# A change to a kernel

A Trainium2 kernel in Tile. Each change is traced through the code before it is run; then its result is given, and at the end why.

## The inputs

From the reference program:

~~~python
D_MODEL = 1024
BATCH = 1
SEQ = 2048
DEPTH = 1
DEC_BATCH = 8
DEC_SEQ = 1
PAST_LEN = 512
PAGE_SIZE = 128
D_MIX = D_MODEL
D_ATT = D_MIX // 2
D_CHK = D_MIX - D_ATT
HEAD_DIM = 64
N_HEADS = D_ATT // HEAD_DIM
CHUNK = 128
CH_GROUP = 128
N_GROUPS = D_CHK // CH_GROUP
Q_BLOCK = 128
EPS = 1e-6
SCALE = HEAD_DIM ** -0.5
SPLIT_IDX = (D_ATT, 2 * D_ATT, 3 * D_ATT, 3 * D_ATT + N_HEADS, 4 * D_ATT + N_HEADS,
             4 * D_ATT + N_HEADS + D_CHK, 4 * D_ATT + N_HEADS + 2 * D_CHK)
D_IN = 4 * D_ATT + N_HEADS + 3 * D_CHK
kernel_name = 'hymba_fox_chunk_gmlp_decode_step'
_drawn_inputs = setup_inputs
def setup_inputs(seed: int = 0) -> dict:
    key = jax.random.key(seed)
    ks = jax.random.split(key, 16)
    f32 = jnp.float32
    n_pages = PAST_LEN // PAGE_SIZE
    n_used = DEC_BATCH * n_pages
    n_phys = n_used + (n_used + 3) // 4
    nrm = jax.random.normal
    x_prompt = nrm(ks[0], (BATCH, SEQ, D_MODEL), f32)
    x_sample = nrm(ks[1], (DEC_BATCH, DEC_SEQ, D_MODEL), f32)
    cache_k = nrm(ks[2], (DEPTH, n_phys, PAGE_SIZE, N_HEADS, HEAD_DIM), f32)
    cache_v = nrm(ks[3], (DEPTH, n_phys, PAGE_SIZE, N_HEADS, HEAD_DIM), f32)
    cache_logf = jax.nn.log_sigmoid(3.0 + nrm(ks[4], (DEPTH, n_phys, PAGE_SIZE, N_HEADS), f32))
    page_table = jax.random.permutation(ks[5], n_phys)[:n_used].reshape(DEC_BATCH, n_pages).astype(jnp.int32)
    g_norm = 1.0 + 0.02 * nrm(ks[6], (DEPTH, D_MODEL), f32)
    w_in = nrm(ks[7], (DEPTH, D_MODEL, D_IN), f32) * D_MODEL ** -0.5
    b_f = 3.0 + 0.5 * nrm(ks[8], (DEPTH, N_HEADS), f32)
    g_q = 1.0 + 0.02 * nrm(ks[9], (DEPTH, HEAD_DIM), f32)
    g_k = 1.0 + 0.02 * nrm(ks[10], (DEPTH, HEAD_DIM), f32)
    g_v = 1.0 + 0.02 * nrm(ks[11], (DEPTH, D_CHK), f32)
    w_s = nrm(ks[12], (DEPTH, N_GROUPS, CHUNK, CHUNK), f32) * CHUNK ** -0.5
    b_s = 1.0 + 0.1 * nrm(ks[13], (DEPTH, N_GROUPS, CHUNK), f32)
    w_out = nrm(ks[14], (DEPTH, D_MIX, D_MODEL), f32) * D_MIX ** -0.5
    return {'x_prompt': x_prompt, 'x_sample': x_sample, 'cache_k': cache_k, 'cache_v': cache_v,
            'cache_logf': cache_logf, 'page_table': page_table, 'g_norm': g_norm, 'w_in': w_in,
            'b_f': b_f, 'g_q': g_q, 'g_k': g_k, 'g_v': g_v, 'w_s': w_s, 'b_s': b_s, 'w_out': w_out}
def setup_inputs(seed=0):
    import zlib
    import numpy as np
    out = dict(_drawn_inputs(seed))
    spreads = {}
    factors = {'cache_logf': 3.08, 'g_norm': 2.721, 'g_q': 25.047, 'g_v': 7.463}
    for name, (base, spread) in spreads.items():
        noise = np.random.default_rng([zlib.crc32(name.encode()), seed]).standard_normal(out[name].shape)
        drawn = base * np.exp(spread * noise) if base else spread * noise
        out[name] = __import__('jax').numpy.asarray(drawn.astype(out[name].dtype))
    for name, factor in factors.items():
        out[name] = (out[name] * factor).astype(out[name].dtype)
    return out
~~~

## The kernel

This version passes the check below. Parts that the changes do not touch are left out, as marked.

~~~python
from contextlib import ExitStack
import concourse.bass as bass
import concourse.tile as tile
from concourse import bass_utils, mybir
from concourse.masks import make_identity
from concourse._compat import with_exitstack
F32 = mybir.dt.float32
F32R = mybir.dt.float32r
BF16 = mybir.dt.bfloat16
I32 = mybir.dt.int32
AF = mybir.ActivationFunctionType
ALU = mybir.AluOpType
AX = mybir.AxisListType
PSUM = bass.MemoryType.PSUM
DRAM = bass.MemoryType.DRAM
P = 128
SEQ = 2048
D = 1024
KT = D // P
NT = SEQ // P
NH = 8
HD = 64
NG = 4
EPS = 1e-6
SCALE = HD ** -0.5
BIG = 1e30
DB = 8
NPG = 4
D_IN = 3592
OQ, OK, OV, OF = 0, 512, 1024, 1536
OZA, OU, OGV, OZC = 1544, 2056, 2568, 3080
NCP = 2
FILL = 0.42
LAG = 4600.0
AVLAG = 3
WK = 10
FGAP = 3000.0
NSC = 3
NTP = 2
NAV = 2
KB0 = (0, 4, 12, 24)
QCS = (0, 1, 2, 3)
POOLSUM = (1, 3)
MLEAD = 1.5
MOFF = 0.2
ACLAG = 4000.0
DEC = 10
@with_exitstack
def hymba_step(ctx, tc, x_prompt, x_sample, cache_k, cache_v, cache_logf, page_table, g_norm, w_in,
               b_f, g_q, g_k, g_v, w_s, b_s, w_out,
               y_prompt, y_sample, k_prompt, v_prompt, logf_prompt,
               k_sample, v_sample, logf_sample, gv_sample):
    nc = tc.nc
# ... lines 54 to 70 left out
    const = ctx.enter_context(tc.tile_pool(name="const", bufs=1))
    big = ctx.enter_context(tc.tile_pool(name="big", bufs=16))
    med = ctx.enter_context(tc.tile_pool(name="med", bufs=11))
    wk = ctx.enter_context(tc.tile_pool(name="wk", bufs=WK))
    sm = ctx.enter_context(tc.tile_pool(name="sm", bufs=12))
    dr = ctx.enter_context(tc.tile_pool(name="dr", bufs=1, space=DRAM))
    cnt = [0]
    def tname(t):
        cnt[0] += 1
        return f"{t}_{cnt[0]}"
    def s8(dt=F32, t="s8"):
        return big.tile([P, 2048], dt, tag="s8", name=tname(t))
    def s4(dt=F32, t="s4"):
        return med.tile([P, D], dt, tag="s4", name=tname(t))
    def raw2():
        return med.tile([P, 512], F32, tag="raw", bufs=3, name=tname("raw"))
    def s2(dt=F32, t="s2"):
        return wk.tile([P, 512], dt, tag="t2", name=tname(t))
    def small(n):
        return sm.tile([P, 8], F32, tag="sm", name=tname("sm"))[:, :n]
    pool_of = {}
    def bank(tag, n=512):
        pool, bufs = pool_of[tag]
        return pool.tile([P, n], F32, tag=tag, bufs=bufs, name=tname(tag))
    class Pe:
        clock = 0.0
        waiting = []
        given = 0
    def pe(ns):
        Pe.clock += ns
    def later(ns, fn):
        Pe.given += 1
        Pe.waiting.append((Pe.clock + ns, Pe.given, fn))
        Pe.waiting.sort(key=lambda w_: w_[:2])
    def pump(all_=False):
        while Pe.waiting and (all_ or Pe.waiting[0][0] <= Pe.clock):
            Pe.waiting.pop(0)[2]()
    def mm(out, lhsT, rhs, start, stop, ns):
        nc.tensor.matmul(out, lhsT, rhs, start=start, stop=stop)
        pe(ns)
    def transpose(out, in_, idn):
        nc.tensor.transpose(out, in_, idn)
        pe(109)
    ctx.enter_context(tc.manual_schedule(engines={mybir.EngineType.PE}))
    ident = const.tile([P, P], F32, name="ident")
    make_identity(nc, ident)
    identb = const.tile([P, P], BF16, name="identb")
# ... lines 118 to 122 left out
    maskb = const.tile([P, 2, P], BF16, name="maskb")
# ... lines 124 to 129 left out
    mhalf = const.tile([P, 8], F32, name="mhalf")
    nc.gpsimd.memset(mhalf, -0.5)
    zero1 = const.tile([P, 1], F32, name="zero1")
    nc.gpsimd.memset(zero1, 0.0)
    pt_sb = const.tile([1, DB * NPG], I32, name="pt_sb")
    nc.gpsimd.dma_start(pt_sb, page_table.rearrange("b n -> (b n)").unsqueeze(0))
    gT = const.tile([P, KT], F32, name="gT")
    nc.scalar.dma_start(gT, g_norm[0].rearrange("(k p) -> p k", p=P), allow_slow_non_contiguous=True)
    gqk = const.tile([P, 2, HD], F32, name="gqk")
# ... lines 139 to 141 left out
    bfb = const.tile([P, NH], F32, name="bfb")
    nc.gpsimd.dma_start(bfb, b_f[0].partition_broadcast(P))
    gvT = const.tile([P, NG], F32, name="gvT")
    nc.gpsimd.dma_start(gvT, g_v[0].rearrange("(g c) -> c g", g=NG), allow_slow_non_contiguous=True)
    bsb = const.tile([P, NG, P], F32, name="bsb")
    nc.gpsimd.dma_start(bsb.rearrange("p g t -> p (g t)"),
                        b_s[0].rearrange("g t -> (g t)").partition_broadcast(P))
    w00 = const.tile([DB, NG], F32, name="w00")
    nc.gpsimd.dma_start(w00, w_s[0][:, 0, 0].partition_broadcast(DB), allow_slow_non_contiguous=True)
    fz_all = const.tile([P, NT, NH], F32, name="fz_all")
    last = const.tile([NH, 4], F32, name="last")
    kbias = const.tile([P, NH, 40], F32, name="kbias")
    qref = const.tile([P, NH, 4], F32, name="qref")
    wst = s4(F32R, "wst").rearrange("s (g t) -> s g t", g=NG)
    hTs = const.tile([P, KT, 40], F32R, name="hTs")
    qk_hi = dr.tile([2 * 512, SEQ], F32, name="qk_hi")
    qk_lo = dr.tile([2 * 512, SEQ], F32, name="qk_lo")
    v_st = dr.tile([SEQ, NH, P], F32, name="v_st")
    mixT = dr.tile([512, SEQ], F32, name="mixT")
    mT = dr.tile([512, SEQ], F32, name="mT")
    zT = dr.tile([512, SEQ], F32, name="zT")
    aT = dr.tile([2, 512, SEQ], F32, name="aT")
    cT = dr.tile([NH, SEQ], F32, name="cT")
    rT = dr.tile([NH, SEQ], F32, name="rT")
    p_s = dr.tile([DB, D_IN], F32, name="p_s")
    q_s = dr.tile([DB, 512], F32, name="q_s")
    ones_d = dr.tile([2, SEQ], F32, name="ones_d")
    mrow = dr.tile([NH, 2, SEQ], F32, name="mrow")
    lastd = dr.tile([NH, 4], F32, name="lastd")
    tiny = dr.tile([3, DB, NH], F32, name="tiny")
    def rstd_of(ss, n, rows, inv_n):
        r = small(n)[:rows]
        nc.gpsimd.tensor_scalar(r, ss, inv_n, EPS, op0=ALU.mult, op1=ALU.add)
        nc.gpsimd.tensor_tensor(r, r, mhalf[:rows, :n], op=ALU.pow)
        return r
    def split(hi, lo, src, eng):
        if eng == "act":
            nc.scalar.copy(hi, src)
        else:
            nc.gpsimd.tensor_scalar(hi, src, 1.0, 0.0, op0=ALU.mult, op1=ALU.add)
        nc.vector.tensor_tensor(lo, src, hi.bitcast(F32), op=ALU.subtract)
    def split_weights(hi, lo, src, g, eng):
        if eng == "act":
            nc.scalar.activation(hi, src, AF.Copy, scale=g)
        else:
            nc.gpsimd.tensor_scalar(hi, src, g, 0.0, op0=ALU.mult, op1=ALU.add)
        nc.vector.scalar_tensor_tensor(lo, src, g, hi.bitcast(F32), op0=ALU.mult, op1=ALU.subtract)
    def log_sigmoid(out, z, rows, n):
# ... lines 190 to 202 left out
        nc.vector.scalar_tensor_tensor(out, z, 0.0, c, op0=ALU.min, op1=ALU.subtract)
    def load_unit(segs, raws=None):
        n = sum(m for _, m in segs)
        out = []
        for k in range(KT):
            if k % 2 == 0:
                hi, lo = (s4(F32R, t)[:, :2 * n].rearrange("p (k f) -> p k f", k=2) for t in ("wh", "wl"))
            raw = (raws[k] if raws else raw2())[:, :n]
            c0 = 0
            for (o, m) in segs:
                nc.sync.dma_start(raw[:, c0:c0 + m], w[k * P:(k + 1) * P, o:o + m])
                c0 += m
            split_weights(hi[:, k % 2], lo[:, k % 2], raw, gT[:, k:k + 1], "pool" if k % 2 else "act")
            out.append((hi[:, k % 2], lo[:, k % 2]))
        return out
    hT = []
    def norm_tile(xa, xv, rows=P):
        nc.sync.dma_start(xv, xa)
        junk = wk.tile([P, D], BF16, tag="t2", name=tname("junk"))[:rows]
        ss = small(1)[:rows]
        nc.scalar.activation(junk, xv, AF.Square, bias=zero1[:rows], accum_out=ss)
        r = rstd_of(ss, 1, rows, 1.0 / D)
        nc.vector.tensor_scalar(xv, xv, r, None, op0=ALU.mult)
        return xv
    xpair = {}
    def norm_prompt(i):
        if i < NT - 2:
            if i % 2 == 0:
                xpair[i // 2] = s8(t="xp")
            xv = xpair[i // 2][:, (i % 2) * D:(i % 2 + 1) * D]
        else:
            xv = s4(t="xt")
        return norm_tile(x[i * P:(i + 1) * P], xv)
# ... lines 236 to 239 left out
        hi, lo = hT[c]
# ... lines 241 to 248 left out
    def turn_sample(hv):
        pt = bank("tp")
        for k in range(KT):
            transpose(pt[:, k * DB:(k + 1) * DB], hv[:, k * P:(k + 1) * P], ident[:DB, :DB])
        p3 = pt[:, :KT * DB].rearrange("p (k t) -> p k t", k=KT)
        nc.vector.memset(hTs.bitcast(F32), 0.0)
        split(hTs[:, :, 0:DB], hTs[:, :, 32:32 + DB], p3, "act")
    def tok_products(unit, n, i):
        hi, lo = hT[i // 2]
        t = slice((i % 2) * P, (i % 2 + 1) * P)
        po = bank("acc")
        for k in range(KT):
            wh, wl = unit[k]
            mm(po[:, :n], hi[:, k, t], wh, k == 0, False, n * 0.422)
            mm(po[:, :n], hi[:, k, t], wl, False, False, n * 0.422)
            mm(po[:, :n], lo[:, k, t], wh, False, k == KT - 1, n * 0.422)
            pump()
        return po
    def sample_products(unit, n, segs):
        po = bank("acc")
        for k in range(KT):
            wh, wl = unit[k]
            mm(po[:40, :n], hTs[:, k], wh, k == 0, False, n * 0.422)
            mm(po[:40, :n], hTs[:, k], wl, False, k == KT - 1, n * 0.422)
            pump()
        t = s2()
        nc.scalar.copy(t[:DB, :n], po[32:32 + DB, :n])
        nc.vector.tensor_tensor(t[:DB, :n], t[:DB, :n], po[:DB, :n], op=ALU.add)
        c0 = 0
        for (o, m) in segs:
            nc.gpsimd.dma_start(p_s[:, o:o + m], t[:DB, c0:c0 + m])
            c0 += m
    def normed(src, n, width, rows=P):
        sq = s2(t="sq")[:rows, :n * width]
        nc.scalar.activation(sq, src, AF.Square, bias=zero1[:rows])
        ss = small(n)[:rows]
        nc.vector.tensor_reduce(ss, sq.rearrange("p (n d) -> p n d", n=n), axis=AX.X, op=ALU.add)
        r = rstd_of(ss, n, rows, 1.0 / width)
        o = s2(t="nrm")[:rows]
        ov = o[:, :n * width].rearrange("p (n d) -> p n d", n=n)
        nc.vector.tensor_tensor(ov, src.rearrange("p (n d) -> p n d", n=n),
                                r.unsqueeze(2).to_broadcast([rows, n, width]), op=ALU.mult)
        return o, ov
    def mul_g(ov, a, b, gap, width, rows=P):
        nc.vector.tensor_tensor(ov[:, a:b], ov[:, a:b], gap.unsqueeze(1).to_broadcast([rows, b - a, width]),
                                op=ALU.mult)
    def qkv_tile(u, unit, i):
        po = tok_products(unit, 392 if u == 3 else 384, i)
        t0 = i * P
        hs = list(range(6 * u, 6 * u + 6))
        nq = len([h for h in hs if h < 8])
        nk = len([h for h in hs if 8 <= h < 16])
        nv = len([h for h in hs if h >= 16])
        m = nq + nk
        if m:
            o, ov = normed(po[:, :m * HD], m, HD)
            if nq:
                mul_g(ov, 0, nq, gqk[:, 0], HD)
            if nk:
                mul_g(ov, nq, m, gqk[:, 1], HD)
                h0 = hs[nq] - 8
                nc.sync.dma_start(k_out[t0:t0 + P, h0 * HD:(h0 + nk) * HD], o[:, nq * HD:m * HD])
            cols = m * HD
            f0 = hs[0] * HD
            def turn():
                pt = bank("tp")
                for j in range(m // 2):
                    transpose(pt[:, j * P:(j + 1) * P], o[:, j * P:(j + 1) * P], ident)
                hi, lo = s2(F32R, "qkh")[:, :cols], s2(F32R, "qkl")[:, :cols]
                split(hi, lo, pt[:, :cols], "act")
                for src, dst in ((hi, qk_hi), (lo, qk_lo)):
                    nc.sync.dma_start(dst[f0:f0 + cols, t0:t0 + P].rearrange("(j p) t -> p j t", p=P),
                                      src.rearrange("p (j t) -> p j t", t=P).bitcast(F32))
            later(LAG, turn)
        if nv:
            c0 = m * HD
            h0 = hs[m] - 16
            vo = s2(t="vo")
            nc.scalar.copy(vo[:, :nv * HD], po[:, c0:c0 + nv * HD])
            nc.sync.dma_start(v_out[t0:t0 + P, h0 * HD:(h0 + nv) * HD], vo[:, :nv * HD])
            for a in range(0, nv, 4):
                b = min(nv, a + 4)
                sv = s2(F32R, "vs")[:, :(b - a) * P].rearrange("p (n e) -> p n e", e=P)
                pv = po[:, c0 + a * HD:c0 + b * HD].rearrange("p (n d) -> p n d", d=HD)
                split(sv[:, :, :HD], sv[:, :, HD:], pv, "act")
                nc.sync.dma_start(v_st[t0:t0 + P, h0 + a:h0 + b], sv.bitcast(F32))
        if u == 3:
            nc.vector.tensor_tensor(fz_all[:, i], po[:, 384:392], bfb, op=ALU.add)
# ... lines 337 to 339 left out
        hi, lo = s2(F32R, "gvh"), s2(F32R, "gvl")
# ... lines 341 to 358 left out
    def feat_steps(po, unit, f0, cp):
        for cc in range(2):
            hi, lo = hT[2 * cp + cc]
            pv = po[:, cc * 256:(cc + 1) * 256]
            for k in range(KT):
                wh, wl = unit[k]
                a, b = wh[:, f0:f0 + P], wl[:, f0:f0 + P]
                mm(pv, a, hi[:, k], k == 0, False, 109)
                mm(pv, a, lo[:, k], False, False, 109)
                mm(pv, b, hi[:, k], False, k == KT - 1, 109)
                yield 327
    def run_steps(g):
        for n, _ in enumerate(g):
            pump()
            if n % DEC == DEC - 1:
                next(dgen, None)
    def twice_silu(po):
        th, sz = s2(t="th"), s2(t="sz")
        nc.scalar.activation(th, po, AF.Tanh, bias=zero1, scale=0.5)
        nc.vector.scalar_tensor_tensor(sz, th, 1.0, po, op0=ALU.add, op1=ALU.mult)
        return sz
    def cols_of(t, f, cp):
        return t[f * P:(f + 1) * P, cp * 512:(cp + 1) * 512]
    def u_steps(unit, f0, f, cp, tag):
        mx = s2(t="mxu")
        nc.sync.dma_start(mx, cols_of(mixT, f, cp))
        po = bank(tag)
        yield from feat_steps(po, unit, f0, cp)
        nc.vector.scalar_tensor_tensor(mx, mx, 0.5, po, op0=ALU.mult, op1=ALU.mult)
        return mx
    def zc_steps(unit, f0, f, cp, tag, mx):
        po = bank(tag)
        yield from feat_steps(po, unit, f0, cp)
        sz = twice_silu(po)
        nc.gpsimd.tensor_tensor(mx, mx, sz, op=ALU.mult)
        nc.sync.dma_start(cols_of(mT, f, cp), mx)
    def za_steps(unit, f0, f, cp, tag):
        po = bank(tag)
        yield from feat_steps(po, unit, f0, cp)
        nc.sync.dma_start(cols_of(zT, f, cp), twice_silu(po))
    def uz_steps(uu, fu, uc, fc, f, cp, tag):
        mx = yield from u_steps(uu, fu, f, cp, tag)
        yield from zc_steps(uc, fc, f, cp, tag, mx)
    def gates():
        css = []
        on = s2(t="on")[:8]
        nc.vector.memset(on, 1.0)
        nc.sync.dma_start(ones_d.rearrange("r (n t) -> (r n) t", n=4), on)
        ones8 = s2(t="ones8")[:NH]
        nc.vector.memset(ones8, 1.0)
        lf = s2(t="lf")[:, :NT * NH]
        log_sigmoid(lf, fz_all.rearrange("p n h -> p (n h)"), P, NT * NH)
        lf3 = lf.rearrange("p (n h) -> p n h", h=NH)
        nc.sync.dma_start(lf_out.rearrange("(n p) h -> p n h", p=P), lf3, allow_slow_non_contiguous=True)
        def turn():
            for b in range(4):
                pt = bank("tp")
                for j in range(4):
                    transpose(pt[:NH, j * P:(j + 1) * P], lf3[:, 4 * b + j], ident)
                lT, cs = s2(t="lT")[:NH], s2(t="cs")[:NH]
                nc.scalar.copy(lT, pt[:NH])
                nc.vector.tensor_tensor_scan(cs, ones8, lT, 0.0 if b == 0 else last[:, b - 1:b],
                                             op0=ALU.mult, op1=ALU.add)
                nc.vector.tensor_copy(last[:, b:b + 1], cs[:, 511:512])
                nc.sync.dma_start(cT[:, b * 512:(b + 1) * 512], cs)
                css.append(cs)
            later(8000, turn_back)
        def turn_back():
            nc.sync.dma_start(lastd, last)
            nc.vector.memset(qref, 0.0)
            nc.sync.dma_start(qref[:, :, 1:4], lastd[:, 0:3].partition_broadcast(P),
                              allow_slow_non_contiguous=True)
            pt = bank("tp")
            for n in range(NT):
                transpose(pt[:, n * NH:(n + 1) * NH], css[n // 4][:, (n % 4) * P:(n % 4 + 1) * P], ident[:NH, :NH])
            cK = pt[:, :NT * NH].rearrange("p (n h) -> p h n", h=NH)
            for c in range(4):
                o, n = KB0[c], 4 * c + 4
                nc.vector.tensor_tensor(kbias[:, :, o:o + n], qref[:, :, c:c + 1].to_broadcast([P, NH, n]),
                                        cK[:, :, :n], op=ALU.subtract)
        later(8000, turn)
    B = DB
    BH = DB * NH
    am_s = dr.tile([B, D], F32, name="am_s")
    z_s = dr.tile([B, 512], F32, name="z_s")
    o_s = dr.tile([B, 512], F32, name="o_s")
    def silu2(z):
        th = s2(t="th")[:B]
        nc.scalar.activation(th, z, AF.Tanh, bias=zero1[:B], scale=0.5)
        nc.vector.scalar_tensor_tensor(th, th, 1.0, z, op0=ALU.add, op1=ALU.mult)
        return th
    def from_ps(o, n=512):
        t = s2(t="ps")[:B, :n]
        nc.sync.dma_start(t, p_s[:, o:o + n])
        return t
    def decode_gate():
        gvn, _ = normed(from_ps(OGV), NG, P, rows=B)
        gvb = s2(t="gvb")[:B]
        nc.sync.dma_start(gvb, g_v[0].partition_broadcast(B))
        nc.vector.tensor_tensor(gvn, gvn, gvb, op=ALU.mult)
        nc.sync.dma_start(gvs_out, gvn)
        m2 = s2(t="m2")[:B]
        m3 = m2.rearrange("p (g c) -> p g c", g=NG)
        nc.vector.tensor_tensor(m3, gvn.rearrange("p (g c) -> p g c", g=NG),
                                w00.unsqueeze(2).to_broadcast([B, NG, P]), op=ALU.mult)
        nc.vector.tensor_tensor(m3, m3, bsb[:B, :, 0:1].to_broadcast([B, NG, P]), op=ALU.add)
        nc.vector.scalar_tensor_tensor(m2, m2, 0.5, from_ps(OU), op0=ALU.mult, op1=ALU.mult)
        nc.vector.tensor_tensor(m2, m2, silu2(from_ps(OZC)), op=ALU.mult)
        nc.sync.dma_start(am_s[:, 512:], m2)
        nc.sync.dma_start(z_s, silu2(from_ps(OZA)))
    def decode_qk():
        nc.sync.dma_start(vs_out, p_s[:, OV:OV + 512])
        qk = []
        for (gi, o) in ((0, OQ), (1, OK)):
            t, ov = normed(from_ps(o), NH, HD, rows=B)
            mul_g(ov, 0, NH, gqk[:B, gi], HD, rows=B)
            qk.append(t)
        qn, kn = qk
        nc.sync.dma_start(ks_out, kn)
        nc.sync.dma_start(q_s, qn)
        t = s2(t="qk")[:B]
        nc.vector.tensor_tensor(t, qn, kn, op=ALU.mult)
        sself = small(NH)[:B]
        nc.vector.tensor_reduce(sself, t.rearrange("p (n d) -> p n d", n=NH), axis=AX.X, op=ALU.add)
        nc.sync.dma_start(tiny[1], sself)
        fz2 = from_ps(OF, NH)
        nc.vector.tensor_tensor(fz2, fz2, bfb[:B], op=ALU.add)
        lf2 = s2(t="lf2")[:B, :NH]
        log_sigmoid(lf2, fz2, B, NH)
        nc.sync.dma_start(lfs_out, lf2)
        nc.sync.dma_start(tiny[0], lf2)
    dmas = [None, None]
    def page_loads(b, g, jobs):
        prev = dmas.pop(0)
        at = pt_sb[0:1, b * NPG + g:b * NPG + g + 1]
        with (tc.issue_after(prev.ins) if prev is not None else ExitStack()):
            reg = nc.sync.value_load(at, min_val=0, max_val=n_phys - 1)
        for src, dst in jobs:
            ins = nc.sync.dma_start(dst, src[bass.ds(reg, 1)].rearrange("o p f -> (o p) f"))
        dmas.append(ins)
    def decode_attention():
# ... lines 500 to 516 left out
        pt = bank("tp")
# ... lines 518 to 521 left out
        pt = bank("tp")
# ... lines 523 to 542 left out
        pt = bank("tp")
# ... lines 544 to 546 left out
        onef, oner = keep[:, 768:776], const.tile([P, 8], F32R, name="oner")
# ... lines 548 to 566 left out
            def summed(b=b, hi=hi, lo=lo):
                po = bank("tp")
                mm(po[:8], oner, hi, True, False, 216)
                mm(po[:8], oner, lo, False, True, 216)
                t = s2(t="ob")[:1]
                nc.scalar.copy(t, po[:1])
                nc.sync.dma_start(o_s[b:b + 1], t)
# ... lines 574 to 589 left out
    def out_sample(am):
        pt = bank("tp")
        for k in range(KT):
            transpose(pt[:, k * B:(k + 1) * B], am[:, k * P:(k + 1) * P], ident[:B, :B])
        p3 = pt[:, :KT * B].rearrange("p (k t) -> p k t", k=KT)
        amT = s2(F32R, "amTs")[:, :KT * 40].rearrange("p (k t) -> p k t", k=KT)
        nc.vector.memset(amT.bitcast(F32), 0.0)
        split(amT[:, :, 0:B], amT[:, :, 32:32 + B], p3, "act")
        xys = s4(t="xys")[:B]
        nc.sync.dma_start(xys, xs)
        yield
        for f in range(2):
            po = bank("acc")
            for k in range(KT):
                wh, wl = (t[:, f * 512:(f + 1) * 512] for t in wo_hl[k])
                mm(po[:40], amT[:, k], wh, k == 0, False, 216)
                mm(po[:40], amT[:, k], wl, False, k == KT - 1, 216)
            t = s2(t="so")[:B]
            nc.scalar.copy(t, po[32:32 + B])
            nc.vector.tensor_tensor(t, t, po[:B], op=ALU.add)
            xf = xys[:, f * 512:(f + 1) * 512]
            nc.vector.tensor_tensor(xf, t, xf, op=ALU.add)
        nc.sync.dma_start(ys, xys)
    SEGS = [[(0, 384)], [(384, 384)], [(768, 384)], [(1152, 392)],
            [(OGV, 512)], [(OU, 256), (OZC, 256)], [(OU + 256, 256), (OZC + 256, 256)], [(OZA, 512)]]
    WID = [sum(m for _, m in s) for s in SEGS]
    order = [3, 0, 1, 2, 4, 5, 6, 7]
    dgen = decode_attention()
    with ExitStack() as p1:
        psa = p1.enter_context(tc.tile_pool(name="psa", bufs=2, space=PSUM, reuse_waits="tile"))
        pool_of.update(acc=(psa, 4), tp=(psa, 2), pm=(psa, 2))
        normd = {0: norm_prompt(0)}
        raws = [s8(t="wraw") for _ in range(2)]
        units = {order[0]: load_unit(SEGS[order[0]], [raws[k // 4][:, (k % 4) * 512:(k % 4 + 1) * 512]
                                                      for k in range(KT)])}
# ... lines 625 to 627 left out
        nc.gpsimd.dma_start(wsr3, w_s[0].rearrange("g t s -> t g s"))
        nc.gpsimd.affine_select(wsr3, wsr3, pattern=[[0, NG], [-1, P]], compare_op=ALU.is_ge, fill=0.0,
                                base=0, channel_multiplier=1)
        def mix_weights():
            wsp = bank("tp")
            for g in range(NG):
                transpose(wsp[:, g * P:(g + 1) * P], wsr[:, g * P:(g + 1) * P], ident)
            wsp3 = wsp.rearrange("s (g t) -> s g t", g=NG)
            split(wst[:, :, :P], wst[:, :, P:], wsp3, "act")
        for pos, u in enumerate(order):
            unit = units.pop(u)
            nxt = order[pos + 1] if pos + 1 < len(order) else None
            if u <= 4:
                for i in range(NT):
                    if pos == 0:
                        if i == 0:
                            turn_tile(0, normd.pop(0))
                        if i + 2 < NT:
                            normd[i + 2] = norm_prompt(i + 2)
                        elif i + 2 == NT:
                            normd["s"] = norm_tile(xs, s4(t="xt")[:DB], DB)
                        if i + 1 < NT:
                            turn_tile(i + 1, normd.pop(i + 1))
                        else:
                            turn_sample(normd.pop("s"))
                        if i == 3:
                            mix_weights()
                    if u <= 3:
                        qkv_tile(u, unit, i)
                    else:
                        gv_tile(unit, i)
                    if i == (NT - 1 if pos == 0 else 7) and nxt is not None:
                        units[nxt] = load_unit(SEGS[nxt])
                sample_products(unit, WID[u], SEGS[u])
                if u == 3:
                    gates()
                if u == 2:
                    decode_qk()
            else:
                sample_products(unit, WID[u], SEGS[u])
                for cp in range(NCP):
                    if u < 7:
                        for f in range(2):
                            run_steps(uz_steps(unit, f * P, unit, 256 + f * P, 2 * (u - 5) + f, cp, "acc"))
                    else:
                        for f in range(4):
                            run_steps(za_steps(unit, f * P, f, cp, "acc"))
                    if u == 7 and cp == 0:
                        decode_gate()
                    if cp == 1 and nxt is not None:
                        units[nxt] = load_unit(SEGS[nxt])
        pump(all_=True)
    p2 = ctx.enter_context(ExitStack())
    psb = p2.enter_context(tc.tile_pool(name="psb", bufs=1, space=PSUM, reuse_waits="tile"))
    pool_of.update(sc=(psb, NSC), tp=(psb, NTP), av=(psb, NAV), fl=(psb, 1))
    def fill_weights(o):
        hi, lo = (s4(F32R, t).rearrange("p (k f) -> p k f", k=KT) for t in ("fh", "fl"))
        for half in range(2):
            raw = raw2().rearrange("p (k f) -> p k f", k=4)
            nc.sync.dma_start(raw, w[half * 512:(half + 1) * 512, o:o + P].rearrange("(k p) f -> p k f", p=P))
            for k in range(4):
                kk = 4 * half + k
                nc.gpsimd.tensor_scalar(raw[:, k], raw[:, k], gT[:, kk:kk + 1], 0.0, op0=ALU.mult, op1=ALU.add)
            sl = slice(4 * half, 4 * half + 4)
            nc.gpsimd.tensor_scalar(hi[:, sl], raw, 1.0, 0.0, op0=ALU.mult, op1=ALU.add)
            nc.gpsimd.tensor_tensor(lo[:, sl], raw, hi[:, sl].bitcast(F32), op=ALU.subtract)
        return [(hi[:, k], lo[:, k]) for k in range(KT)]
    def filler():
        jobs = [(o + f * P, f) for f in range(4) for o in (OZA, OU, OZC)] if NCP < 4 else []
        nxt = fill_weights(jobs[0][0]) if jobs else None
        mxs = {}
        for n, (o, f) in enumerate(jobs):
            unit = nxt
            if n + 1 < len(jobs):
                nxt = fill_weights(jobs[n + 1][0])
            for cp in range(NCP, 4):
                if n % 3 == 0:
                    yield from za_steps(unit, 0, f, cp, "fl")
                elif n % 3 == 1:
                    mxs[cp] = yield from u_steps(unit, 0, f, cp, "fl")
                else:
                    yield from zc_steps(unit, 0, f, cp, "fl", mxs.pop(cp))
                yield 0
    fgen = filler()
    debt, hold = [0.0], [0.0]
    def fill(ns):
        debt[0] += ns
        while debt[0] > 0 and Pe.clock >= hold[0]:
            got = next(fgen, None)
            if got is None:
                return
            if got == 0:
                hold[0] = Pe.clock + FGAP
            debt[0] -= got
    def load_head(h):
        k1, nb, k2, vst = s8(F32R, "k1"), s8(t="nb"), s8(F32R, "k2"), s8(F32R, "vst")
        b = 512 + h * HD
        nc.sync.dma_start(k1[:HD].bitcast(F32), qk_hi[b:b + HD])
        nc.sync.dma_start(k1[HD:].bitcast(F32), qk_lo[b:b + HD])
        q1 = load_hi(h, 0)
        nc.sync.dma_start(nb, cT[h].partition_broadcast(P))
        nc.sync.dma_start(k2[:HD].bitcast(F32), qk_hi[b:b + HD])
        nc.sync.dma_start(k2[HD:HD + 2].bitcast(F32), ones_d)
        v3 = vst.rearrange("p (n e) -> p n e", e=P)
        nc.sync.dma_start(v3.bitcast(F32), v_st[:, h].rearrange("(n p) e -> p n e", p=P))
        return dict(h=h, k1=k1, k2=k2, nb=nb, vst=v3, q1=q1)
    def pieces(nk):
        n = (nk + 511) // 512
        if nk % n == 0 and (nk // n) % 2 == 0 and nk // n >= 256:
            return [(a * (nk // n), nk // n) for a in range(n)]
        return [(a * 512, min(512, nk - a * 512)) for a in range(n)]
    def load_queries(h, c):
        t = s4(F32R, "q2")
        a, cs = h * HD, slice(c * 512, (c + 1) * 512)
        nc.sync.dma_start(t[:HD, :512].bitcast(F32), qk_hi[a:a + HD, cs])
        nc.sync.dma_start(t[HD:, :512].bitcast(F32), qk_hi[a:a + HD, cs])
        nc.sync.dma_start(t[:HD, 512:].bitcast(F32), qk_lo[a:a + HD, cs])
        nc.sync.dma_start(t[HD:HD + 2, 512:].bitcast(F32), mrow[h, :, cs])
        return t
    def load_hi(h, c):
        t = s4(F32R, "q1")
        a, cs = h * HD, slice(c * 1024, (c + 1) * 1024)
        nc.sync.dma_start(t[:HD].bitcast(F32), qk_hi[a:a + HD, cs])
        nc.sync.dma_start(t[HD:].bitcast(F32), qk_hi[a:a + HD, cs])
        return t
    def maxima(hd):
        h = hd["h"]
        mn = sm.tile([P, NT], F32, tag="mn", bufs=2, name=tname("mn"))
        for c in range(2):
            q = hd["q1"]
            if c == 0:
                hd["q1"] = load_hi(h, 1)
            for i in range(8 * c, 8 * c + 8):
                part = small(4)
                cut = pieces((i + 1) * P)
                for n, (c0, m) in enumerate(cut):
                    sp = bank("tp")[:, :m]
                    end = n == len(cut) - 1
                    mm(sp, q[:, (i % 8) * P:(i % 8 + 1) * P], hd["k1"][:, c0:c0 + m], True, not end, max(m, 256) * 0.422)
                    if end:
                        mm(sp[:, m - P:], identb, maskb[:, 0], False, True, 56)
                    nc.vector.tensor_tensor_reduce(out=sp, in0=sp, in1=hd["nb"][:, c0:c0 + m], scale=1.0,
                                                   scalar=(3.0e38 if n == 0 else part[:, n - 1:n]),
                                                   op0=ALU.add, op1=ALU.min,
                                                   accum_out=mn[:, i:i + 1] if end else part[:, n:n + 1])
                    yield m * 0.422
        md = sm.tile([P, NT], F32, tag="md", bufs=2, name=tname("md"))
        mx = sm.tile([P, 2, NT], F32R, tag="mx", bufs=2, name=tname("mx"))
        nc.gpsimd.tensor_tensor(md.rearrange("p (c n) -> p c n", c=4), qref[:, h].unsqueeze(2).to_broadcast([P, 4, 4]),
                                mn.rearrange("p (c n) -> p c n", c=4), op=ALU.subtract)
        nc.gpsimd.tensor_scalar(mx[:, 0], md, 1.0, 0.0, op0=ALU.mult, op1=ALU.add)
        nc.gpsimd.tensor_tensor(mx[:, 1], md, mx[:, 0].bitcast(F32), op=ALU.subtract)
        def turn():
            pt = bank("tp")
            transpose(pt[:2 * NT, :P], mx.rearrange("p r n -> p (r n)").bitcast(F32), ident)
            t = s2(t="mt")[:2 * NT, :P]
            nc.scalar.copy(t, pt[:2 * NT, :P])
            nc.sync.dma_start(mrow[h].rearrange("r (n p) -> (r n) p", p=P), t)
        later(2500, turn)
    avq = []
    def run_av(keep):
        while len(avq) > keep:
            avq.pop(0)()
    due = {}
    def flush(slot, fn=None):
        if slot in due and fn in (None, due[slot]):
            due.pop(slot)()
    def values(hd):
        h = hd["h"]
        pump(all_=True)
        rs = sm.tile([P, NT], F32, tag="rs", bufs=2, name=tname("rs"))
        nxt = load_queries(h, QCS[0])
        for at, c in enumerate(QCS):
            q = nxt
            if at < 3:
                nxt = load_queries(h, QCS[at + 1])
            acc = aux[:, (at % 2) * 512:(at % 2 + 1) * 512]
            st = {}
            for kt in range(4 * c + 4):
                n0 = max(0, kt - 4 * c) * P
                ns = max(512 - n0, 256) * 0.422
                sp = bank("sc")
                ks = slice(kt * P, (kt + 1) * P)
                mm(sp[:, n0:], hd["k1"][:, ks], q[:, n0:512], True, False, ns)
                if kt >= 4 * c:
                    mm(sp[:, n0:n0 + P], identb, maskb[:, 1], False, False, 56)
                mm(sp[:, n0:], hd["k2"][:HD + 2, ks], q[:HD + 2, 512 + n0:], False, True, ns)
                if kt == 0:
                    flush(at % 2)
                p = acc if kt == 0 else s2(t="p")
                nc.scalar.activation(p[:, n0:], sp[:, n0:], AF.Exp, bias=kbias[:, h, KB0[c] + kt:KB0[c] + kt + 1], scale=-1.0)
                hi, lo = s2(F32R, "ph"), s2(F32R, "pl")
                split(hi[:, n0:], lo[:, n0:], p[:, n0:], "act")
                if kt > 0:
                    (nc.gpsimd if c in POOLSUM else nc.vector).tensor_tensor(acc[:, n0:], acc[:, n0:], p[:, n0:], op=ALU.add)
                def step(kt=kt, hi=hi, lo=lo, n0=n0, ns=ns, acc=acc, c=c, st=st, at=at):
                    if kt == 0:
                        st["av"] = bank("av")
                    av, fin = st["av"], kt == 4 * c + 3
                    mm(av[:, n0:], hd["vst"][:, kt], hi[:, n0:], kt == 0, False, ns)
                    mm(av[:, n0:], hd["vst"][:, kt], lo[:, n0:], False, fin, ns)
                    if fin:
                        t = s2(t="at")
                        nc.scalar.copy(t, av)
                        for e in range(2):
                            o = h * HD
                            nc.sync.dma_start(aT[e, o:o + HD, c * 512:(c + 1) * 512], t[e * HD:(e + 1) * HD])
                        def add_up():
                            pt = bank("tp")
                            for j in range(4):
                                transpose(pt[:, j * P:(j + 1) * P], acc[:, j * P:(j + 1) * P], ident)
                            nc.vector.tensor_reduce(rs[:, 4 * c:4 * c + 4], pt.rearrange("p (j k) -> p j k", j=4),
                                                    axis=AX.X, op=ALU.add)
                        due[at % 2] = add_up
                        later(ACLAG, lambda: flush(at % 2, add_up))
                avq.append(step)
                c0 = Pe.clock
                run_av(AVLAG)
                yield 2 * ns + Pe.clock - c0
        def done():
            nc.vector.reciprocal(rs, rs)
            pt = bank("tp")
            transpose(pt[:NT, :P], rs, ident)
            t = s2(t="rt")[:NT, :P]
            nc.scalar.copy(t, pt[:NT, :P])
            nc.sync.dma_start(rT[h].rearrange("(n p) -> n p", p=P), t)
        avq.append(lambda: later(ACLAG + 3000, done))
    MT = 17408 * 0.422
    VT = 17408 * 0.422 * 4
    def merge(vg, mg, ratio):
        vdone = mdone = 0.0
        while vg or mg:
            if mg and (not vg or mdone / MT <= (vdone / VT - MOFF) * MLEAD):
                c = next(mg, None)
                if c is None:
                    mg = None
                    continue
                mdone += c
            else:
                c = next(vg, None)
                if c is None:
                    vg = None
                    continue
                vdone += c
            fill(c * ratio)
            pump()
    heads = {0: load_head(0)}
    aux = s8(t="aux")
    for _ in dgen:
        pass
    merge(None, maxima(heads[0]), 2.0)
    for h in range(NH):
        hd = heads.pop(h)
        if h + 1 < NH:
            heads[h + 1] = load_head(h + 1)
        merge(values(hd), maxima(heads[h + 1]) if h + 1 < NH else None, FILL)
    run_av(0)
    pump(all_=True)
    hold[0] = 0.0
    while next(fgen, None) is not None:
        pass
    p2.close()
    psc = ctx.enter_context(tc.tile_pool(name="psc", bufs=1, space=PSUM, reuse_waits="tile"))
    pool_of.update(acc=(psc, 5), tp=(psc, 3))
    wo_hl = []
    for k in range(KT):
        if k < 7:
            t = s8(F32R, "wo")
            hi, lo = t[:, :D], t[:, D:]
        else:
            hi, lo = s4(F32R, "woh"), s4(F32R, "wol")
        for b in range(2):
            raw = raw2()
            nc.sync.dma_start(raw, wo[k * P:(k + 1) * P, b * 512:(b + 1) * 512])
            split(hi[:, b * 512:(b + 1) * 512], lo[:, b * 512:(b + 1) * 512], raw, "pool" if b else "act")
        wo_hl.append((hi, lo))
    def rows_of(t, t0):
        return t[:, t0:t0 + P].rearrange("(k p) t -> p k t", p=P)
    def out_tile(i):
        t0 = i * P
        az = s4(t="az")
        a4, z4 = (az[:, b * 512:(b + 1) * 512].rearrange("p (k t) -> p k t", k=4) for b in range(2))
        m4, r4, b4 = (s2(t=t).rearrange("p (k t) -> p k t", k=4) for t in ("m4", "r4", "b4"))
        nc.sync.dma_start(a4, rows_of(aT[0], t0))
        nc.sync.dma_start(b4, rows_of(aT[1], t0))
        nc.sync.dma_start(z4, rows_of(zT, t0))
        nc.sync.dma_start(m4, rows_of(mT, t0))
        rv = rT[:, t0:t0 + P].rearrange("(k o) t -> o k t", o=2)
        for o in range(2):
            nc.sync.dma_start(r4[o * HD:(o + 1) * HD], rv[o].partition_broadcast(HD))
        xy = s4(t="xy")
        nc.sync.dma_start(xy, x[t0:t0 + P])
        nc.gpsimd.tensor_tensor(a4, a4, b4, op=ALU.add)
        nc.gpsimd.tensor_tensor(z4, z4, r4, op=ALU.mult)
        nc.vector.scalar_tensor_tensor(a4, a4, 0.5, z4, op0=ALU.mult, op1=ALU.mult)
        hi, lo = (s4(F32R, t).rearrange("p (k t) -> p k t", k=KT) for t in ("amh", "aml"))
        split(hi[:, 4:], lo[:, 4:], m4, "act")
        split(hi[:, :4], lo[:, :4], a4, "act")
        for f in range(2):
            fs = slice(f * 512, (f + 1) * 512)
            po = bank("acc")
            for n, k in enumerate((4, 5, 6, 7, 0, 1, 2, 3)):
                wh, wl = wo_hl[k]
                mm(po, hi[:, k], wh[:, fs], n == 0, False, 216)
                mm(po, hi[:, k], wl[:, fs], False, False, 216)
                mm(po, lo[:, k], wh[:, fs], False, n == KT - 1, 216)
                yield 648
            nc.vector.tensor_tensor(xy[:, fs], xy[:, fs], po, op=ALU.add)
        nc.sync.dma_start(y[t0:t0 + P], xy)
    outs = [out_tile(i) for i in range(NT)]
    am = decode_out()
    for i, g in enumerate(outs):
        for _ in g:
            pump()
        if i == 12:
            gs = out_sample(am)
            next(gs)
        if i == 13:
            next(gs, None)
_INS = ['x_prompt', 'x_sample', 'cache_k', 'cache_v', 'cache_logf', 'page_table', 'g_norm', 'w_in',
        'b_f', 'g_q', 'g_k', 'g_v', 'w_s', 'b_s', 'w_out']
_OUTS = [((1, 2048, 1024), 'float32'), ((8, 1, 1024), 'float32'), ((1, 1, 2048, 8, 64), 'float32'),
         ((1, 1, 2048, 8, 64), 'float32'), ((1, 1, 2048, 8), 'float32'), ((1, 8, 1, 8, 64), 'float32'),
         ((1, 8, 1, 8, 64), 'float32'), ((1, 8, 1, 8), 'float32'), ((1, 8, 1, 4, 128), 'float32')]
def kernel(**inputs):
# ... lines 953 to 959 left out
    for name in _INS:
        a = _np.ascontiguousarray(inputs[name])
        arrays[f"in_{name}_dram"] = a
        args.append(nc.dram_tensor(f"in_{name}_dram", a.shape, _mybir.dt.from_np(a.dtype), kind="ExternalInput").ap())
    for i, (shape, dtype) in enumerate(_OUTS):
        dt = _mybir.dt.from_np(_np.dtype(dtype))
        args.append(nc.dram_tensor(f"out_{i}_dram", shape, dt, kind="ExternalOutput").ap())
# ... lines 967 to 971 left out
~~~

## The check

Each version is built for the chip and then run in the instruction-level simulator with its race detector on. The run must end, and the outputs must be finite and agree with the reference within bounds. A version can fail by a data race, a semaphore race, a deadlock, NaN or inf, wrong values, a read of memory that it has not written, or a refusal by the build. The simulator fills memory that was never written with NaN and refuses most reads of bytes that still belong to an earlier tile. Tile gives a tile its slot at its first write; tiles of one tag take their slots in the order in which the code first writes them, while other ready work may be reordered; a deadlock over slots is found when the kernel is built.

## Change 1, to the kernel above

~~~diff
--- before.py
+++ after.py
@@ -33,6 +33,7 @@
 FILL = 0.42
 LAG = 4600.0
 AVLAG = 3
+NPAIR = 5
 WK = 10
 FGAP = 3000.0
 NSC = 3
@@ -40,11 +41,12 @@
 NAV = 2
 KB0 = (0, 4, 12, 24)
 QCS = (0, 1, 2, 3)
-POOLSUM = (1, 3)
-MLEAD = 1.5
-MOFF = 0.2
+POOLSUM = (0, 1, 2, 3)
+AHEAD = 0.6
+QLEAD = 4
+PRE = 2.0
 ACLAG = 4000.0
-DEC = 10
+DEC = 6
 @with_exitstack
 def hymba_step(ctx, tc, x_prompt, x_sample, cache_k, cache_v, cache_logf, page_table, g_norm, w_in,
                b_f, g_q, g_k, g_v, w_s, b_s, w_out,
@@ -652,6 +654,8 @@
                             turn_sample(normd.pop("s"))
                         if i == 3:
                             mix_weights()
+                    if u == 4 and i == 4:
+                        decode_qk()
                     if u <= 3:
                         qkv_tile(u, unit, i)
                     else:
@@ -661,8 +665,6 @@
                 sample_products(unit, WID[u], SEGS[u])
                 if u == 3:
                     gates()
-                if u == 2:
-                    decode_qk()
             else:
                 sample_products(unit, WID[u], SEGS[u])
                 for cp in range(NCP):
@@ -676,6 +678,8 @@
                         decode_gate()
                     if cp == 1 and nxt is not None:
                         units[nxt] = load_unit(SEGS[nxt])
+        for _ in dgen:
+            pass
         pump(all_=True)
     p2 = ctx.enter_context(ExitStack())
     psb = p2.enter_context(tc.tile_pool(name="psb", bufs=1, space=PSUM, reuse_waits="tile"))
@@ -737,6 +741,9 @@
             return [(a * (nk // n), nk // n) for a in range(n)]
         return [(a * 512, min(512, nk - a * 512)) for a in range(n)]
     def load_queries(h, c):
+        while (h, c) not in shifted:
+            if next(mgen, None) is None:
+                pump(all_=True)
         t = s4(F32R, "q2")
         a, cs = h * HD, slice(c * 512, (c + 1) * 512)
         nc.sync.dma_start(t[:HD, :512].bitcast(F32), qk_hi[a:a + HD, cs])
@@ -771,39 +778,47 @@
                                                    op0=ALU.add, op1=ALU.min,
                                                    accum_out=mn[:, i:i + 1] if end else part[:, n:n + 1])
                     yield m * 0.422
-        md = sm.tile([P, NT], F32, tag="md", bufs=2, name=tname("md"))
-        mx = sm.tile([P, 2, NT], F32R, tag="mx", bufs=2, name=tname("mx"))
-        nc.gpsimd.tensor_tensor(md.rearrange("p (c n) -> p c n", c=4), qref[:, h].unsqueeze(2).to_broadcast([P, 4, 4]),
-                                mn.rearrange("p (c n) -> p c n", c=4), op=ALU.subtract)
-        nc.gpsimd.tensor_scalar(mx[:, 0], md, 1.0, 0.0, op0=ALU.mult, op1=ALU.add)
-        nc.gpsimd.tensor_tensor(mx[:, 1], md, mx[:, 0].bitcast(F32), op=ALU.subtract)
+                if i % 4 == 3:
+                    shifts(h, i // 4, mn)
+    shifted = set()
+    def shifts(h, c, mn):
+        mx = sm.tile([P, 2, 4], F32R, tag="mx", bufs=2, name=tname("mx"))
+        m4 = mn[:, 4 * c:4 * c + 4]
+        md = small(4)
+        nc.vector.tensor_scalar(md, m4, -1.0, qref[:, h, c:c + 1], op0=ALU.mult, op1=ALU.add)
+        nc.vector.tensor_copy(mx[:, 0], md)
+        nc.vector.tensor_tensor(mx[:, 1], md, mx[:, 0].bitcast(F32), op=ALU.subtract)
         def turn():
+            shifted.add((h, c))
             pt = bank("tp")
-            transpose(pt[:2 * NT, :P], mx.rearrange("p r n -> p (r n)").bitcast(F32), ident)
-            t = s2(t="mt")[:2 * NT, :P]
-            nc.scalar.copy(t, pt[:2 * NT, :P])
-            nc.sync.dma_start(mrow[h].rearrange("r (n p) -> (r n) p", p=P), t)
-        later(2500, turn)
+            transpose(pt[:8, :P], mx.rearrange("p r n -> p (r n)").bitcast(F32), ident)
+            t = s2(t="mt")[:8, :P]
+            nc.scalar.copy(t, pt[:8, :P])
+            for r in range(2):
+                nc.sync.dma_start(mrow[h, r, c * 512:(c + 1) * 512].rearrange("(n p) -> n p", p=P), t[4 * r:4 * r + 4])
+        later(1500, turn)
     avq = []
     def run_av(keep):
         while len(avq) > keep:
             avq.pop(0)()
     due = {}
+    nt = [0]
+    qload = {}
     def flush(slot, fn=None):
         if slot in due and fn in (None, due[slot]):
             due.pop(slot)()
     def values(hd):
         h = hd["h"]
-        pump(all_=True)
         rs = sm.tile([P, NT], F32, tag="rs", bufs=2, name=tname("rs"))
-        nxt = load_queries(h, QCS[0])
         for at, c in enumerate(QCS):
-            q = nxt
-            if at < 3:
-                nxt = load_queries(h, QCS[at + 1])
-            acc = aux[:, (at % 2) * 512:(at % 2 + 1) * 512]
+            q = qload.pop((h, c))
+            acc = accs[at % 2]
             st = {}
             for kt in range(4 * c + 4):
+                if kt == 4 * c + 4 - QLEAD:
+                    to = (h, QCS[at + 1]) if at < 3 else (h + 1, QCS[0])
+                    if to[0] < NH:
+                        qload[to] = load_queries(*to)
                 n0 = max(0, kt - 4 * c) * P
                 ns = max(512 - n0, 256) * 0.422
                 sp = bank("sc")
@@ -816,7 +831,9 @@
                     flush(at % 2)
                 p = acc if kt == 0 else s2(t="p")
                 nc.scalar.activation(p[:, n0:], sp[:, n0:], AF.Exp, bias=kbias[:, h, KB0[c] + kt:KB0[c] + kt + 1], scale=-1.0)
-                hi, lo = s2(F32R, "ph"), s2(F32R, "pl")
+                pair = ring[nt[0] % NPAIR]
+                nt[0] += 1
+                hi, lo = pair[:, :512], pair[:, 512:]
                 split(hi[:, n0:], lo[:, n0:], p[:, n0:], "act")
                 if kt > 0:
                     (nc.gpsimd if c in POOLSUM else nc.vector).tensor_tensor(acc[:, n0:], acc[:, n0:], p[:, n0:], op=ALU.add)
@@ -854,33 +871,38 @@
         avq.append(lambda: later(ACLAG + 3000, done))
     MT = 17408 * 0.422
     VT = 17408 * 0.422 * 4
-    def merge(vg, mg, ratio):
-        vdone = mdone = 0.0
-        while vg or mg:
-            if mg and (not vg or mdone / MT <= (vdone / VT - MOFF) * MLEAD):
-                c = next(mg, None)
-                if c is None:
-                    mg = None
-                    continue
-                mdone += c
-            else:
-                c = next(vg, None)
-                if c is None:
-                    vg = None
-                    continue
-                vdone += c
-            fill(c * ratio)
-            pump()
-    heads = {0: load_head(0)}
-    aux = s8(t="aux")
-    for _ in dgen:
-        pass
-    merge(None, maxima(heads[0]), 2.0)
+    heads = {}
+    def all_maxima():
+        for h in range(NH):
+            yield from maxima(heads[h])
+    mgen = all_maxima()
+    heads[0] = load_head(0)
+    aux = s8(F32R, "aux")
+    ring = [aux[:, :D], aux[:, D:]] + [s4(F32R, "pair") for _ in range(NPAIR - 2)]
+    accs = [s2(t="acc") for _ in range(2)]
+    mdone = 0.0
+    while mdone < AHEAD * MT:
+        c = next(mgen)
+        mdone += c
+        fill(c * PRE)
+        pump()
+    qload[0, QCS[0]] = load_queries(0, QCS[0])
     for h in range(NH):
-        hd = heads.pop(h)
         if h + 1 < NH:
             heads[h + 1] = load_head(h + 1)
-        merge(values(hd), maxima(heads[h + 1]) if h + 1 < NH else None, FILL)
+        vdone = 0.0
+        for c in values(heads[h]):
+            vdone += c
+            fill(c * FILL)
+            pump()
+            while mdone / MT < min(h + vdone / VT + AHEAD, NH):
+                m = next(mgen, None)
+                if m is None:
+                    mdone = NH * MT
+                    break
+                mdone += m
+                fill(m * FILL)
+                pump()
     run_av(0)
     pump(all_=True)
     hold[0] = 0.0
~~~

### Trace

1. Hunks in order.
- Constants: `NPAIR = 5`, `POOLSUM` all four chunks, `AHEAD`, `QLEAD = 4`, `PRE`, `DEC = 6`.
- `decode_qk()` moves from the end of u == 2 to u == 4, i == 4; it touches `p_s`, `q_s`, `tiny`, tags t2 and sm.
- The drain of `dgen` moves into the `psa` scope; its "tp" banks come from `psa`.
- `load_queries` drives `mgen` until `(h, c)` is in `shifted`.
- `shifts`: per chunk, `mx` [P, 2, 4] F32R (2 bufs), `md` from sm, VectorE ops, a "tp" bank, two DMAs into `mrow`.
- `values`: `pump(all_=True)` removed, queries through `qload`, `acc` from `accs` (t2), hi/lo from `ring`.
- Driver: one `mgen` over all heads; `aux` F32R; three s4 "pair" tiles and two t2 "acc" tiles live through the phase.

2. Moved `decode_qk`. `order` runs u = 3, 0, 1, 2 before 4, so `sample_products` has written `p_s` columns 0..1544, which covers OQ, OK, OV, OF. `dgen` first advances in `run_steps` at u = 5, after `q_s` and `tiny` are written. The moved drain sits after all `sample_products` and `decode_gate`. `decode_attention` is partly left out; its use of `s2` is not counted here.

3. `shifts` values. Old: `md = qref - mn`. New: `m4 * -1.0 + qref[:, h, c:c+1]`, the same number, with a [P, 1] pointer scalar on partition 0. After the transpose row `r*4+n` holds `mx[:, r, n]`; `t[4r:4r+4]` goes to `mrow[h, r, c*512 + n*128 + p]`. `i % 4 == 3` gives c = 0..3, and `mn[:, 4c:4c+4]` is complete then. `mx` slot reuse: shifts(0,0) to shifts(0,2) are 0.422 × (3328 + 5376) ns apart, above 1500, with pumps in the driver loops. Layout and operands hold.

4. Can `mgen` reach a missing `heads[h]`? Per head the yields sum to 128 × 136 = 17408 columns, equal to `MT`. During values(h), `mdone/MT` stops just past h + vdone/VT + 0.6 ≤ h + 1.6, inside head h+1, loaded at the loop top. `load_queries(h, 3)` comes at kt = 8 of c = 2, vdone ≈ 0.43, so `mgen` is at h + 1.03, past shifts(h, 3). If its `turn` is still waiting, the `while` advances `mgen` without pumping until exhaustion, which would hit `heads[h+2]`. shifts(h,3) runs on the `next` after the last yield, near vdone = 0.40; each values step adds over 800 ns to `Pe.clock`, plus maxima and filler, and `pump()` follows each. Step sums: c = 0 is about 0.08 (0.055 for h = 0), c = 1 about 0.20, each full c = 2 step 0.029; 0.40 is crossed near kt = 4 or 5 of c = 2, three or more steps before kt = 8. The 1500 ns delay has passed.

5. Ring reuse. Step n writes `ring[n % 5]`; `run_av(AVLAG)` keeps 3, so the matmuls reading step n are traced during step n+3, before the rewrite at n+5. Tile orders the rewrite behind those reads. Columns below n0 are neither written nor read. `run_av(0)` at the end drains the rest.

6. `accs` reuse. `flush(at % 2)` at kt == 0 precedes the Exp into `acc`. The last step of chunk c is popped three steps later and sets `due`; chunk c+1 has at least 4 steps, so `due` is set before chunk c+2 starts. For c = 3 to c = 1 of the next head, c = 0 has 4 steps: fin pops at its kt = 2. `done` is queued after fin with delay ACLAG + 3000, after `add_up`. `rs` with 2 bufs is first written in `add_up` of chunk 0; the `done` of head h-1 is long traced by head h+1.

7. Tag s4, `bufs=11`. Long-lived tiles in this phase: 3 "pair" (new, until the last AV matmul). `wst` was last read in `gv_tile`, as far as printed. Filler: `fh`, `fl` for the current and next job, 4; `fill_weights(jobs[n+1])` is written while the previous unit's matmuls are already traced, so a transient 6 resolves. `q1`: at c == 0 both `q` and the new `hd["q1"]` are live, 2; `load_head(h+1)` adds one while head h may hold its second, so at most 3 (at the loop top `mgen` is at h + 0.6, in c = 1, so only one of head h: 2). `q2`: current plus next, 2. Total 3 + 4 + 2 + 2 = 11. Tiles left by the decode path (`keep`, the result for `decode_out`) are in lines left out. The passing code had 4 + 2 + 2 = 8 plus those.

8. Is 11 reached at once? Two `q1` are live from `load_hi(h+1, 1)` until i = 7 of head h+1, i.e. `mgen` from h+1.0 to h+1.26, vdone 0.40 to 0.66. `load_queries(h, 3)` at vdone about 0.5 falls inside, with `q` of c = 2 still read by steps 8..11. So 2 + 2 + 3 + 4 = 11 while the filler has two units. Filler switch: writing the new `nxt` needs two slots; the old unit's readers were all traced earlier on PE, so its release precedes. Exactly 11 fits with no spare.

9. Tag t2, `WK = 10`. New: 2 `accs` held; removed: `ph`, `pl`, up to 8 held under AVLAG. Filler `mxs` hold 2, the rest are short-lived. Pressure falls.

10. Tag s8, `bufs=16`. `hT` (allocation left out) serves the filler; with hi/lo for chunks 4..7 that is 8 tiles if chunks 0..3 are released. Heads: 4 + 4, plus `aux` gives 17 at first count, against 16. Resolving: `nb` of head h is read only by maxima. In the passing code `maxima(h)` had ended before `load_head(h+1)`, so 3 + 4 + 1 + 8 = 16 exactly at h = 0. Now, at `load_head(h+1)`, `mgen` is at h + 0.6 and `hd["nb"]` is still read by `tensor_tensor_reduce` for the remaining tiles: 17 live. `hT[c]` is read as `hi[:, k]` against 256 columns with KT = 8, 2048 elements F32R each, the s8 size; `cp in range(NCP, 4)` reads `hT[4..7]`.

11. Does the 17th resolve? First writes: k1, nb, k2, vst of h+1; `vst` is the 17th and waits for a release. The release of `nb(h)` needs the rest of maxima(h), which needs PE through vdone 0.40 of values(h). Those steps need `load_queries(h, 1)`, traced at kt = 0 of c = 0, after the `vst` DMA, on the same sync queue but tag s4. Same-tag first writes are ordered; other ready work on the sync queue may pass, so the `vst` load can be deferred until `nb(h)` frees. `vst(h+1)` is first needed in values(h+1). No cycle follows: the count of 17 only delays one load.

12. New operands. GpSimd sums touch SBUF only. `ring` slices are F32R written by the same `split`. `tensor_copy` into F32R `mx[:, 0]` on VectorE rounds as the earlier GpSimd writer did; `aux` halves are read only after `split` writes them. The removed `pump(all_=True)` guarded `mrow`; `shifted` is set inside the `turn` that traces the `mrow` DMAs before `load_queries` reads them.

13. Weighing. No fault is shown on the printed lines. The riskiest new access is the `mrow` read in `load_queries`, closed by `while (h, c) not in shifted`. The remaining risk is slot pressure: s4 at exactly 11 of 11, s8 at 17 resolved by deferral; either would show as a deadlock at build. The forecast is a pass.

Verdict before the run: it passes the check (chance of passing: 62 in 100).

### Result

The version deadlocked.

~~~text
DeadlockException: Deadlock detected!
Tile raw_1358_8368 (needed by I-8369, InstDMACopy from kernel.py::691) is waiting for a slot of tag 'raw' of pool 'med' (bufs=3); all of that tag's slots are held by raw_1236_7796, raw_1237_7804, raw_1357_8360.
Tile aux_1126_7363 (needed by I-7622, InstTensorCopy from kernel.py::181) is waiting for a slot of tag 's8' of pool 'big' (bufs=16); all of that tag's slots are held by hh_103_649, hh_124_770, hh_145_891, hh_167_1013, hl_104_650, hl_125_771, hl_146_892, hl_168_1014, k1_1121_7350, k1_1195_7598, k2_1123_7352, k2_1197_7600, nb_1122_7351, nb_1196_7599, vst_1124_7353, vst_1198_7601.
If the tiles on a line above must be live at the same time, raise bufs= for their tag or give some of them another tag.
  line 989, in kernel: with _tile.TileContext(nc, schedule_with_timeline_sim=True) as tc:
~~~

## Trying a fix

The aux line names 16 holders of 's8': eight `hh`/`hl`, and k1, nb, k2, vst of heads 0 and 1. The tile is allocated before the head-1 loads, but its first write is the `split` copy I-7622 of `values(heads[0])`, after vst_1198_7601. Since `merge(None, maxima(heads[0]), 2.0)` went, `nb_1122` is still live there: `AHEAD` stops the maxima at 0.6. Its last readers need score matmuls traced behind the first AV matmul, which reads aux, and PE order is manual: a cycle. Step 11 counted 17 but took `vst` for the last. The 'raw' line is likely fallout: filler `fh` writes queue behind 'pair' first writes that stalled PE withholds. A repair must give aux its slot before `load_head(1)`; then `vst` of head 1 waits harmlessly.

~~~diff
--- before.py
+++ after.py
@@ -879,4 +879,5 @@
     heads[0] = load_head(0)
     aux = s8(F32R, "aux")
+    nc.vector.memset(aux.bitcast(F32), 0.0)
     ring = [aux[:, :D], aux[:, D:]] + [s4(F32R, "pair") for _ in range(NPAIR - 2)]
     accs = [s2(t="acc") for _ in range(2)]
~~~

At the memset 8 + 4 tiles are live, so aux is the 13th; k1, nb, k2 of head 1 make 16 and its `vst` waits for `nb` of head 0, whose readers no longer need it. Later heads defer `k2` and `vst` likewise, behind the previous AV steps and `nb`. The same bitcast memset is used on `hTs`. The risk left is tag 's4' at 11 of 11, plus value or race faults that the deadlock hid. Chance of passing: 77 in 100.

The patched version passed the check.

The pass confirms that an early slot for `aux` ends the deadlock; the patched version was not run on a chip. That `raw` only followed is borne out as far as its line is gone; why `fh` queued stays an inference. The try's "A repair must give aux its slot before `load_head(1)`" is too strict: by the slot count it is enough that `aux` is first written ahead of head 1's `vst`, or that `nb` of head 0 can be released without any instruction that needs `aux`. The patch cures the fault. It gives up an early load of head 1's `vst` and adds a full-tile write before `ring[0]`'s first `split`; a memset of a slice of `aux` would claim the slot too.

## Why change 1 failed

The check states the deciding rule: a tile gets its slot at its first write, and one tag's tiles are first written in code order. The order that closes the cycle comes from `tc.manual_schedule` for PE.

In the passing kernel `merge(None, maxima(heads[0]), 2.0)` ended before `load_head(1)`, so `nb` of head 0 could be released and `aux` fitted as the 16th tile, although it was first written late there as well.

On a chip. The build stops while the instructions are being ordered, so no program exists and nothing reaches a chip.

The trace in hindsight. Step 10's count of 17 holds at `load_head(1)`. For h ≥ 1 it misses one tile: three AV steps of head h - 1 still wait in `avq` at the loop top and hold its `vst`, so while `hT[4..7]` are live the count is 18. Step 11 went wrong in "`vst` is the 17th and waits for a release": it assumed that `aux` already held a slot. Nothing printed in the failing version writes `aux` between its `s8` call and `load_head(h + 1)` at h = 0. Same-tag order also forbids `aux` from passing a deferred `vst`. Step 13's "No fault is shown on the printed lines" falls with step 11. Its "No cycle follows" and "only delays one load" are false too. The patched version makes step 11's assumption true; by the count of 18 two loads, `k2` and `vst`, are deferred for each later head while those tiles are live, and it passes.

Step 4's "vdone ≈ 0.43" at kt = 8 of c = 2 is false; 34560/69632 gives about 0.50 for h ≥ 1, as step 8 uses, and 32768/69632 gives about 0.47 for h = 0, where `avq` starts empty. Its bound of h + 1.6 is slightly low as well: the steps of one head sum to 71680 columns for h ≥ 1, so `vdone / VT` ends near 1.03 and the bound is about h + 1.63, still inside head h+1. Step 6's "fin pops at its kt = 2" is off by one: `done` also takes a place in `avq`, so kt = 0 of the next head pops two entries and fin pops at kt = 1. That is earlier, so the conclusion of step 6 stands. For the same reason step 5's "traced during step n+3" is one step late for the last two steps of a head, and its conclusion stands too.

The other risk named, s4 at 11 of 11, is not in the message; the patched version keeps the three "pair" tiles and passes.

To carry over. When a change lengthens a tile's life so that a tag's live count exceeds `bufs`, list that tag's first writes in code order, for the first loop trip and for a later one, to see which tile is left without a slot. Then check whether the release of any slot it could take depends on an instruction that itself waits for that tile, directly or through an order that Tile may not change, such as that of a manually scheduled engine or of one tag's first writes.
